# A change to a kernel

A Trainium2 kernel in raw Bass. Each change is traced through the code before it is run; then its result is given, and at the end why.

## The inputs

From the reference program:

~~~python
D_MODEL = 1024
BATCH = 1
SEQ = 256
DEPTH = 2
N_A_LAYERS = DEPTH // 2
N_B_LAYERS = DEPTH - N_A_LAYERS
POOL_WINDOWS = (2, 4, 8, 16)
N_POOL_GROUPS = len(POOL_WINDOWS)
POOL_GROUP = D_MODEL // N_POOL_GROUPS
HEAD_DIM = 128
N_HEADS = D_MODEL // HEAD_DIM
MOBA_BLOCK = 256
MOBA_TOPK = 3
Q_CHUNK = 64
D_FF = ((8 * D_MODEL // 3 + 255) // 256) * 256
ROPE_THETA = 10000.0
EPS = 1e-6
N_SUBLAYERS = 3
N_MOD = 3 * N_SUBLAYERS
MACARON_WEIGHT = 0.5
DEPTH_2 = 1
CHUNK = 64
Q_BLOCK = 128
SSM_WIDTH = 1024
SSM_GROUP = 16
SSM_GROUPS = SSM_WIDTH // SSM_GROUP
SSM_STATE = 64
DT_MIN = 1e-3
DT_MAX = 1e-1
MLA_HEADS = 16
QK_NOPE = 64
QK_ROPE = 32
V_HEAD = 64
Q_LORA = 256
KV_LORA = 256
MLA_WIDTH = MLA_HEADS * V_HEAD
ROPE_BASE = 10000.0
IN_SPLITS = (SSM_WIDTH, SSM_WIDTH, Q_LORA, KV_LORA, QK_ROPE, MLA_WIDTH, D_MODEL, D_MODEL)
IN_WIDTH = sum(IN_SPLITS)
_drawn_inputs = setup_inputs
def setup_inputs(seed=0):
    out = dict(first_inputs(seed))
    for name, value in second_inputs(seed + 1).items():
        if name != "x":
            out[name + "_2"] = value
    return out
def setup_inputs(seed=0):
    import zlib
    import numpy as np
    out = dict(_drawn_inputs(seed))
    spreads = {}
    factors = {'kv_norm': 5.585,
     'k_norm': 8.0,
     'q_norm': 8.0,
     'b_ada_2': 5.838,
     'g_pre_2': 8.0,
     'ssm_log_dt_2': 31.88,
     'ssm_a_re_2': 64.0,
     'ssm_a_im_2': 24.328,
     'ssm_b_re_2': 36.48,
     'ssm_b_im_2': 36.208,
     'ssm_c_re_2': 35.024,
     'ssm_c_im_2': 37.456,
     'b_glu_2': 64.0,
     'g_q_norm_2': 8.0,
     'g_kv_norm_2': 8.0,
     'g_post_2': 64.0}
    for name, (base, spread) in spreads.items():
        noise = np.random.default_rng([zlib.crc32(name.encode()), seed]).standard_normal(out[name].shape)
        drawn = base * np.exp(spread * noise) if base else spread * noise
        out[name] = __import__('jax').numpy.asarray(drawn.astype(out[name].dtype))
    for name, factor in factors.items():
        out[name] = (out[name] * factor).astype(out[name].dtype)
    return out
~~~

## The kernel

This version passes the check below. Parts that the changes do not touch are left out, as marked.

~~~python
from contextlib import ExitStack
import numpy as np
import concourse.bass as bass
from concourse import mybir
F32 = mybir.dt.float32
F32R = mybir.dt.float32r
I32 = mybir.dt.int32
ALU = mybir.AluOpType
ACT = mybir.ActivationFunctionType
AX = mybir.AxisListType.X
P = 128
D = 1024
KT = D // P
T = 256
# ... lines 15 to 18 left out
HEADS_2, QK_2, V_2 = 16, 96, 64
# ... lines 20 to 29 left out
GW = 512
N_G = 46
G_PRE, G_POOL = 4, 1
# ... lines 33 to 67 left out
for _name, _n in [("c", 8), ("c2", 8), ("logdt", 32), ("lr", 32), ("li", 32), ("bias", N_MOD), ("norm_g", 48),
# ... lines 69 to 72 left out
CON, NC_ = {}, 0
for _name, _n in [("eps", 1), ("ident", 128), ("ones", 128), ("rot1", 128), ("rot2", 96), ("cos1", T), ("sin1", T),
                  ("mask", 2 * T), ("cnt", 64), ("invf", 1)]:
    CON[_name] = NC_
    NC_ += _n
POOL_W = (2, 4, 8, 16)
PAD = 16
# ... lines 80 to 90 left out
def build_program(nc, stream, gstream, vecs_d, cons_d, mask2_d, xin, pos_d, ssm_b, ssm_c, out):
    with ExitStack() as ctx:
        def sb(name, shape, dt=F32):
            return ctx.enter_context(nc.sbuf_tensor(name, shape, dt))
        def sem(name):
            return ctx.enter_context(nc.semaphore(name))
        land = sb("land", [P, LAND, WIDTH])
        w_hi = sb("w_hi", [P, RING, WIDTH], F32R)
        w_lo = sb("w_lo", [P, RING, WIDTH], F32R)
        x = sb("x", [P, KT, T])
        x_hi = sb("x_hi", [P, KT, T], F32R)
        x_lo = sb("x_lo", [P, KT, T], F32R)
        a_hi = sb("a_hi", [P, KT, T], F32R)
        a_lo = sb("a_lo", [P, KT, T], F32R)
        h_hi = sb("h_hi", [P, 2, T], F32R)
        h_lo = sb("h_lo", [P, 2, T], F32R)
        vecs = sb("vecs", [P, NV])
        cons = sb("cons", [P, NC_])
        rh = sb("rh", [P, 2 * T])
        base_t = sb("base_t", [P, 2, 32, CH])
        chunk_t = sb("chunk_t", [P, 2, 32, NCH])
        ssm_s = sb("ssm_s", [P, 20, 32])
        coef = sb("coef", [P, 9, 32])
# ... lines 114 to 120 stand in the diff
            v = arena[:, kb * 256:kb * 256 + n]
            names = "abcd"[:len(shape)]
            if len(shape) == 1:
                return v
            kw = {names[i]: shape[i] for i in range(1, len(shape))}
            return v.rearrange(f"p ({' '.join(names)}) -> p {' '.join(names)}", **kw)
        def region_at(col, shape):
            n = int(np.prod(shape))
            v = arena[:, col:col + n]
# ... lines 130 to 132 left out
        rx = region(79, [T])
        g_land = region(0, [2, 8, GW])
        g_acc = region(32, [2, GW])
        silu_b = region(36, [2, T])
        hid = region(38, [2, T])
        kT = region(40, [HEADS_1, T])
        v1 = region(48, [2, D])
        t_buf = region(56, [KT, T])
        qT = region(64, [HEADS_1, T])
        win_h = region(40, [KT, PAD + T])
        win_a = region_at(64 * 256, [KT, PAD + T])
        win_b = region_at(64 * 256 + KT * (PAD + T), [6, PAD + T])
        rope_sq, rope_kn, rope_t = region(56, [2, T]), region(58, [2, T]), region(60, [2, 2, T])
        ws1 = [(region(72, [4, T]), region(76, [2, 384])), (region(32, [4, T]), region(36, [2, 384]))]
        uT = region(0, [KT, T])
        q2 = region(8, [HEADS_2, T])
        k2 = region(24, [HEADS_2, T])
        v2 = region(40, [2, D])
# ... lines 151 to 162 stand in the diff
        zs_t = region(32, [KT, T])
        b_sb = region(40, [2, KT, P])
        mrg = region(48, [KT, T])
        gs_t = region(8, [KT, T])
        cc = region(72, [2, 32, 32])
        c_raw = region(64, [2, 32, 32])
        o_raw = region(8, [KT, T])
        acc4 = ctx.enter_context(nc.psum_tensor("acc4", [P, 4, 512], F32))
        tiles = ctx.enter_context(nc.psum_tensor("tiles", [P, 2, 512], F32))
        nrm = ctx.enter_context(nc.psum_tensor("nrm", [P, 512], F32))
        mods = ctx.enter_context(nc.psum_tensor("mods", [P, 512], F32))
        yT = [acc4[:, n // 2, (n % 2) * T:(n % 2 + 1) * T] for n in range(KT)]
        landed = [sem(f"landed{i}") for i in range(LAND)]
        hi_done = sem("hi_done")
        lo_done = sem("lo_done")
        used = sem("used")
        g_landed = [sem(f"g_landed{i}") for i in range(2)]
        g_step = sem("g_step")
        g_done = sem("g_done")
# ... lines 182 to 187 stand in the diff
        part_done = sem("part_done")
        x_upd = sem("x_upd")
        sq_done, nrm_done, rt_done = sem("sq_done"), sem("nrm_done"), sem("rt_done")
        t_done, xh_done, xl_done = sem("t_done"), sem("xh_done"), sem("xl_done")
        silu_done, hh_done, h_done = sem("silu_done"), sem("hh_done"), sem("h_done")
        dve_s, act_s, pool_s = sem("dve_s"), sem("act_s"), sem("pool_s")
        csilu_done, ang_done, sin_done = sem("csilu_done"), sem("ang_done"), sem("sin_done")
        hread_done, v_done = sem("hread_done"), sem("v_done")
        hsq_done, hs_done, hrt_done = sem("hsq_done"), sem("hs_done"), sem("hrt_done")
        kn_done, hrot_done, rope_done = sem("kn_done"), sem("hrot_done"), sem("rope_done")
        s_done, sm_done, mx_done, ex_done = sem("s_done"), sem("sm_done"), sem("mx_done"), sem("ex_done")
        pn_done, pt_done, pe_done = sem("pn_done"), sem("pt_done"), sem("pe_done")
        af_done, ah_done, al_done = sem("af_done"), sem("ah_done"), sem("al_done")
        lsq_done, lsum_done, lrt_done = sem("lsq_done"), sem("lsum_done"), sem("lrt_done")
        krot_done, kr_done, kb_done = sem("krot_done"), sem("kr_done"), sem("kb_done")
        qrot_done, qrope_done = sem("qrot_done"), sem("qrope_done")
        base_done = sem("base_done")
        tab_done, cc_done = sem("tab_done"), sem("cc_done")
        bu_done, bu_free, zz_done, y_done = sem("bu_done"), sem("bu_free"), sem("zz_done"), sem("y_done")
        yp_done, gel_done, gv_done = sem("yp_done"), sem("gel_done"), sem("gv_done")
        zm_done = sem("zm_done")
        vs_done, zp_done = sem("vs_done"), sem("zp_done")
        fin_done = sem("fin_done")
# ... lines 211 to 219 left out
        def con(name, n):
            return cons[:, CON[name]:CON[name] + n]
        ident, ones = con("ident", P), con("ones", P)
        cos1, sin1 = con("cos1", T), con("sin1", T)
# ... lines 224 to 226 left out
        SPLITS = {0: 1, 1: 2, 2: 3, 3: 4, 4: 5, 5: 6, 6: 7, 7: 8}
# ... lines 228 to 231 left out
        def load_unit(sp, u, slot, i=0):
            if u >= LAND:
                sp.wait_ge(lo_done, i * 12 + (u - LAND + 1))
            sp.dma_start(land[:, slot], stream[i * 12 + u]).then_inc(landed[slot], 16)
        def split_hi(act, u, i=0):
# ... lines 237 to 239 left out
            nc.scalar.copy(w_hi[:, u % RING], land[:, u % LAND]).then_inc(hi_done, 1)
        def split_lo(dve, u, i=0):
            dve.wait_ge(hi_done, i * 12 + (u + 1))
            nc.vector.tensor_tensor(w_lo[:, u % RING], land[:, u % LAND], w_hi[:, u % RING].bitcast(F32),
                                    ALU.subtract).then_inc(lo_done, 1)
        def products(pe, outs, pairs, start=True, stop=True, **kw):
            last = None
            for n, (lh, ll, rh, rl) in enumerate(pairs):
# ... lines 248 to 256 left out
        def _(sp):
            def g_load(b, i=0):
                if b >= 2:
                    sp.wait_ge(g_done, i * 2 + (b - 1))
                sp.dma_start(g_land[:, b % 2], gstream[i * 2 + b]).then_inc(g_landed[b % 2], 16)
            def units(name, n):
                for u in range(UNIT[name], UNIT[name] + n):
                    load_unit(sp, u, u % LAND)
            n_first = CON["ones"] + P
            sp.dma_start(vecs[:], vecs_d).then_inc(vec_in, 16)
            g_load(0)
            sp.dma_start(cons[:, 0:n_first], cons_d[:, 0:n_first]).then_inc(one_in, 16)
            g_load(1)
            sp.dma_start(x[:], xin).then_inc(x_in, 16)
            g_load(2)
            g_load(3)
# ... lines 273 to 278 stand in the diff
                    g_load(b)
                    b += 1
                for u in range(base, base + 5):
                    if not (f == 0 and u < LAND):
                        load_unit(sp, u, u % LAND)
                u = base + 5
                for reps, vector in SEGMENTS[f]:
                    with sp.Fori(0, reps) as i:
                        for m in range(4):
                            if vector and m % 2 == 0:
                                g_load(b + m // 2, i)
                            for s in range(3):
                                load_unit(sp, u + 3 * m + s, (u + 3 * m + s) % LAND, i)
                    u += 12 * reps
                    b += 2 * reps if vector else 0
                load_unit(sp, u, u % LAND)
                if f == 0:
                    g_load(G_PRE + 11)
                    units("pool", 2)
                elif f == 1:
                    units("kv", 16)
                elif f == 2:
                    units("q", 8)
# ... lines 302 to 308 stand in the diff
            sp.wait_ge(kb_done, 1)
            sp.dma_start(c_raw, ssm_c).then_inc(c_in, 16)
            units("zm", 8)
            units("glm", 6)
            wait_tile(sp, att2_tile(7))
            sp.dma_start(b_sb, ssm_b).then_inc(b_in, 16)
            for u in range(UNIT["glm"] + 6, N_UNITS):
                load_unit(sp, u, u % LAND)
            for k in range(KT):
                sp.wait_ge(fin_done, k + 1)
                sp.dma_start(out[:, k], x[:, k]).then_inc(out_st, 16)
            sp.wait_ge(out_st, 16 * KT)
        @block.tensor
        def _(pe):
            def reduce_block(b, i=0):
                pe.wait_ge(g_done, i * 2 + (b + 1))
                for q in range(4):
                    m = nc.tensor.matmul(mods[:, bass.ds(i * 8 + (4 * b + q), 1)],
                                         g_acc[:, b % 2, q * P:(q + 1) * P], ones[:, 0:1], start=True, stop=True)
                m.then_inc(g_red, 1)
            def sum_squares(n):
                if n:
                    pe.wait_ge(rt_done, n)
                for k in range(KT):
                    pe.wait_ge(sq_done, KT * n + k + 1)
                    m = nc.tensor.matmul(nrm[:, 0:T], ones, t_buf[:, k], start=(k == 0), stop=(k == KT - 1))
# ... lines 335 to 344 left out
            def gate_unit(base, j, u, i, first=None):
                pe.wait_ge(lo_done, i * 12 + (u + 1))
                for k in range(KT):
                    if first is not None:
                        pe.wait_ge(xl_done, KT * (first - 1) + k + 1)
                    m = products(pe, tiles[:, j % 2, 0:T], [(*w_tile(u, k * P, P), x_hi[:, k], x_lo[:, k])],
                                 start=(k == 0), stop=(k == KT - 1))
                m.then_inc(used, 1)
            def up_unit(j, u, i):
                pe.wait_ge(lo_done, i * 12 + (u + 1))
                m = products(pe, tiles[:, j % 2, T:2 * T],
                             [(*w_tile(u, k * P, P), x_hi[:, k], x_lo[:, k]) for k in range(KT)])
# ... lines 357 to 367 left out
            def ffn(f, stage):
                base, o0, b = FFN_BASE[f], TILE[f"ffn{f}"], G_FFN[f]
                nd = OWNER[:o0].count("d")
                for j in range(2):
                    wait_bank(pe, o0 + j)
                    gate_unit(base, j, g_unit(base, j), 0, SPLITS[stage] if j == 0 else None)
# ... lines 374 to 377 left out
                if G_FIRST[f]:
                    reduce_block(b)
                    b += 1
                j0 = 2
                for reps, vector in SEGMENTS[f]:
                    with pe.Fori(0, reps) as i:
                        for m in range(4):
# ... lines 385 to 390 left out
                            if vector and m % 2 == 1:
                                reduce_block(b + m // 2, i)
# ... lines 393 to 402 left out
            def head_rot(n):
# ... lines 404 to 407 left out
                nc.tensor.matmul(nrm[:], con("rot1", P), rope_kn, start=True, stop=True).then_inc(hrot_done, 1)
# ... lines 409 to 413 left out
            rot2 = cons[0:QK_2, CON["rot2"]:CON["rot2"] + QK_2]
            def attention(n0, groups, tile, qq, kk, vv, parts, vdim, ws, ready, beside=None):
# ... lines 416 to 426 left out
                for g in range(groups):
# ... lines 428 to 442 left out
                    for h in range(2):
                        head = 2 * g + h
                        if vdim == P:
                            dst = tiles[:, tile(g) % 2, h * T:(h + 1) * T]
                        else:
                            dst = tiles[h * vdim:(h + 1) * vdim, tile(g) % 2, 0:T]
                        nc.tensor.matmul(dst, vv[:, 0, head * vdim:(head + 1) * vdim], pt[:, h, 0:T],
                                         start=True, stop=False)
                        m = nc.tensor.matmul(dst[:, P:T], vv[:, 1, head * vdim:(head + 1) * vdim], pt[:, h, T:T + P],
                                             start=False, stop=True)
                    m.then_inc(part_done, 1)
                    if beside:
                        beside(g)
            pe.wait_ge(one_in, 16)
            reduce_block(0)
            reduce_block(1)
            sum_squares(0)
            for b in range(2, G_PRE):
# ... lines 461 to 467 stand in the diff
                for g in range(2):
                    for n in range(2):
                        o = TILE["pool"] + 4 * q + 2 * g + n
                        k0 = 4 * q + 2 * g
                        wait_bank(pe, o)
                        pe.wait_ge(xl_done, KT * (SPLITS[1] - 1) + k0 + 2)
                        m = products(pe, tiles[:, o % 2, 0:T],
# ... lines 475 to 480 stand in the diff
            for h in range(HEADS_1):
                column_unit(UNIT["kv"] + h, TILE["k"] + h, x_hi, x_lo, xl_done if h == 0 else None,
                            KT * (SPLITS[3] - 1))
                head_steps(0, h)
            for k in range(KT):
                u = UNIT["kv"] + 8 + k
                pe.wait_ge(lo_done, u + 1)
                for tt in range(2):
                    rows = (x_hi[:, k, tt * P:(tt + 1) * P], x_lo[:, k, tt * P:(tt + 1) * P])
# ... lines 490 to 496 left out
            for h in range(HEADS_1):
                column_unit(UNIT["q"] + h, TILE["q"] + h, x_hi, x_lo, xl_done if h == 0 else None, KT * (SPLITS[5] - 1))
# ... lines 499 to 510 left out
            for n in range(4):
                column_unit(UNIT["lat"] + n, TILE["lat"] + n, x_hi, x_lo, xl_done if n == 0 else None,
                            KT * (SPLITS[7] - 1))
            column_unit(UNIT["kr"], TILE["kr"], x_hi, x_lo, n_out=QK_2)
            for n in range(2):
                column_unit(UNIT["u"] + n, TILE["u"] + n, x_hi, x_lo)
# ... lines 517 to 523 left out
            nc.tensor.matmul(acc4[0:QK_2, 2, 0:T], rot2, kr_buf[0:QK_2, 0], start=True, stop=True).then_inc(krot_done, 1)
            for n in range(2, KT):
                column_unit(UNIT["u"] + n, TILE["u"] + n, x_hi, x_lo)
            for n in range(4):
# ... lines 528 to 531 left out
                for pair in range(2):
                    o = TILE["qup"] + 2 * n + pair
                    wait_bank(pe, o)
                    for h in range(2):
                        m = products(pe, tiles[0:QK_2, o % 2, h * T:(h + 1) * T],
                                     [(*w_tile(u, k * 384 + (2 * pair + h) * QK_2, QK_2), a_hi[:, k], a_lo[:, k])
# ... lines 538 to 612 left out
        def _(act):
            chain = [0]
            def link(ins):
                chain[0] += 1
                ins.then_inc(act_s, 1)
                act.wait_ge(act_s, chain[0])
# ... lines 619 to 621 left out
            def squares(n, ready):
                nc.scalar.activation(eps_root, con("eps", 1), ACT.Sqrt)
                for k in range(KT):
                    ready(k)
                    nc.scalar.square(t_buf[:, k], x[:, k]).then_inc(sq_done, 1)
                act.wait_ge(nrm_done, n + 1)
                nc.scalar.activation(rx, nrm[:, 0:T], ACT.Sqrt, bias=con("eps", 1), scale=1.0 / D).then_inc(rt_done, 1)
            def norm_hi(stage):
                n = SPLITS[stage] - 1
                for k in range(KT):
                    act.wait_ge(t_done, KT * n + k + 1)
                    nc.scalar.activation(x_hi[:, k], t_buf[:, k], ACT.Identity,
                                         bias=coef[:, stage, 8 + k:9 + k]).then_inc(xh_done, 1)
# ... lines 635 to 658 left out
            def head_square(n, src):
                if n:
                    act.wait_ge(hs_done, n)
                nc.scalar.square(rope_sq, src).then_inc(hsq_done, 1)
            def head_root(n):
# ... lines 664 to 666 left out
                nc.scalar.activation(rh[:], nrm[:], ACT.Sqrt, bias=con("eps", 1),
# ... lines 668 to 674 left out
            def evacuate(o, src, dst, func=ACT.Copy, **kw):
                wait_tile(act, o)
                nc.scalar.activation(dst, src, func, **kw).then_inc(freed["a"], 1)
            def tile_of(name, n):
                return tiles[:, (TILE[name] + n) % 2, 0:T]
            def exps(n, g, ws, scale):
                sm, pt = ws[g % 2]
                act.wait_ge(mx_done, n + 1)
                for r in range(4):
                    nc.scalar.activation(sm[:, r], sm[:, r], ACT.Exp, bias=att_s[:, g % 2, 4 + r:5 + r], scale=scale,
                                         accum_out=att_s[:, g % 2, 8 + r:9 + r]).then_inc(ex_done, 1)
            def probs_t(n, g, ws, tile):
# ... lines 687 to 690 left out
                nc.scalar.copy(pt, acc4[:, 2:4, 0:384]).then_inc(pe_done, 1)
# ... lines 692 to 694 left out
            act.wait_ge(ang_done, 1)
            link(nc.scalar.activation(ssm_s[:, 1], ssm_s[:, 2], ACT.Exp))
            act.wait_ge(ang_done, 2)
            nc.scalar.activation(ssm_s[:, 5:7], ssm_s[:, 3:5], ACT.Sin).then_inc(sin_done, 1)
            act.wait_ge(one_in, 16)
            squares(0, lambda k: act.wait_ge(x_in, 16))
            for k in range(3):
                split_hi(act, k)
            norm_hi(0)
            ffn(0, 3)
# ... lines 705 to 713 stand in the diff
            norm_hi(2)
            ffn(1, 3)
            split("kv", 0, 4)
            squares(3, lambda k: act.wait_ge(x_upd, KT + k + 1))
            norm_hi(3)
            for h in range(16):
                if h < HEADS_1:
                    evacuate(TILE["k"] + h, tile_of("k", h), kT[:, h])
                head_steps(0, h, TILE["k"], kT)
                split_hi(act, UNIT["kv"] + h + 4)
            act.wait_ge(used, UNIT["ffn2"])
            nc.scalar.copy(v1[:, 0], acc4[:, 0:2].rearrange("p a b -> p (a b)")).then_inc(v_done, 1)
# ... lines 726 to 735 left out
            def att_hi(g):
                wait_tile(act, TILE["att1"] + g)
                nc.scalar.copy(a_hi[:, 2 * g:2 * g + 2],
# ... lines 739 to 767 left out
            evacuate(TILE["kr"], tile_of("kr", 0)[0:QK_2], kr_buf[0:QK_2, 0])
            ahead()
            act.wait_ge(ang_done, 3)
            nc.scalar.activation(rope2[64:96], ang[64:96, 0:2], ACT.Sin).then_inc(sin_done, 1)
            for n in range(KT):
                evacuate(TILE["u"] + n, tile_of("u", n), uT[:, n])
                ahead()
                if n == 1:
                    act.wait_ge(lsum_done, 1)
                    nc.scalar.activation(rh[:], nrm[:], ACT.Sqrt, bias=con("eps", 1), scale=1.0 / 256).then_inc(lrt_done, 1)
                if n == 3:
                    for k in range(4):
                        act.wait_ge(af_done, k + 1)
                        nc.scalar.copy(a_hi[:, k], lat_n[:, k]).then_inc(ah_done, 1)
            for g in range(8):
                o = TILE["qup"] + g
                evacuate(o, tiles[0:QK_2, o % 2].rearrange("p (h t) -> p h t", h=2), q2[0:QK_2, 2 * g:2 * g + 2])
# ... lines 785 to 804 left out
            for n in range(KT):
                act.wait_ge(af_done, 4 + n + 1)
                nc.scalar.copy(a_hi[:, n], t_buf[:, n]).then_inc(ah_done, 1)
# ... lines 808 to 810 left out
            def gelu_hi(f):
                act.wait_ge(gel_done, f + 1)
                nc.scalar.copy(a_hi[:, f], gel[:, f]).then_inc(ah_done, 1)
# ... lines 814 to 829 left out
            for n in range(KT):
                if n >= 2:
                    act.wait_ge(gv_done, n - 1)
                evacuate(TILE["glu"] + 2 * n, tile_of("glu", 2 * n), sig_t[:, n % 2], ACT.Sigmoid,
                         bias=vec("b_glu", 8 + n))
                ahead(2)
                if n >= 1:
                    act.wait_ge(gv_done, n)
                    nc.scalar.copy(x_hi[:, n - 1], gel[:, n - 1]).then_inc(xh_done, 1)
            act.wait_ge(gv_done, KT)
            nc.scalar.copy(x_hi[:, 7], gel[:, 7]).then_inc(xh_done, 1)
            for n in range(KT):
                ahead()
                act.wait_ge(af_done, 12 + n + 1)
                nc.scalar.copy(a_hi[:, n], mrg[:, n]).then_inc(ah_done, 1)
            for n in range(KT):
# ... lines 846 to 848 left out
                nc.scalar.square(t_buf[:, n], o_raw[:, n]).then_inc(sq_done, 1)
            act.wait_ge(nrm_done, 8)
            nc.scalar.activation(rx, nrm[:, 0:T], ACT.Sqrt, bias=con("eps", 1), scale=1.0 / D).then_inc(rt_done, 1)
        @block.vector
        def _(dve):
            chain = [0]
            blocks = [G_PRE]
            V = nc.vector
            def link(ins):
                chain[0] += 1
                ins.then_inc(dve_s, 1)
                dve.wait_ge(dve_s, chain[0])
            def g_part(b, k, vector, i=0):
# ... lines 862 to 868 left out
                else:
                    dve.wait_ge(g_step, i * 14 + (7 * b + k))
                    V.scalar_tensor_tensor(out=acc, in0=rows, scalar=cv, in1=acc, op0=ALU.mult,
                                           op1=ALU.add).then_inc(g_done if k == 7 else g_step, 1)
            def g_block(b):
                for k in range(8):
                    g_part(b, k, "silu")
            def hidden(f, j, i, per):
# ... lines 877 to 886 left out
                V.tensor_tensor(h_lo[:, j % 2], hid[:, j % 2], h_hi[:, j % 2].bitcast(F32),
                                ALU.subtract).then_inc(h_done, 1)
            def gate_coef(stage, col, weight):
                dve.wait_ge(g_red, blocks[0])
                link(V.tensor_tensor(coef[:, stage, 24:32], mods[:, col:col + 8], vec("bias", col, 8), ALU.add))
                if isinstance(weight, float):
                    link(V.tensor_scalar(coef[:, stage, 16:24], coef[:, stage, 24:32], 1.0, weight, ALU.add, ALU.mult))
                else:
                    link(V.scalar_tensor_tensor(out=coef[:, stage, 16:24], in0=coef[:, stage, 24:32], scalar=1.0,
                                                in1=weight, op0=ALU.add, op1=ALU.mult))
            def norm_coef(stage):
                sh, sc, (gname, g0) = STAGE[stage]
                dve.wait_ge(g_red, blocks[0])
                link(V.tensor_tensor(coef[:, stage, 24:32], mods[:, sc:sc + 8], vec("bias", sc, 8), ALU.add))
                link(V.scalar_tensor_tensor(out=coef[:, stage, 0:8], in0=coef[:, stage, 24:32], scalar=1.0,
                                            in1=vec(gname, g0, 8), op0=ALU.add, op1=ALU.mult))
                link(V.tensor_tensor(coef[:, stage, 8:16], mods[:, sh:sh + 8], vec("bias", sh, 8), ALU.add))
            def root(n):
                dve.wait_ge(rt_done, n + 1)
                link(V.reciprocal(rx, rx))
            def norm_t(stage):
                for k in range(KT):
                    V.scalar_tensor_tensor(out=t_buf[:, k], in0=x[:, k], scalar=coef[:, stage, k:k + 1], in1=rx,
                                           op0=ALU.mult, op1=ALU.mult).then_inc(t_done, 1)
# ... lines 911 to 913 left out
            def norm_lo(stage, k):
                n = SPLITS[stage] - 1
                dve.wait_ge(xh_done, KT * n + k + 1)
                dve.wait_ge(t_done, KT * n + k + 1)
                V.scalar_tensor_tensor(out=x_lo[:, k], in0=t_buf[:, k], scalar=coef[:, stage, 8 + k:9 + k],
                                       in1=x_hi[:, k].bitcast(F32), op0=ALU.add, op1=ALU.subtract).then_inc(xl_done, 1)
            def update(k, src, stage, signal):
                V.scalar_tensor_tensor(out=x[:, k], in0=src, scalar=coef[:, stage, 16 + k:17 + k], in1=x[:, k],
                                       op0=ALU.mult, op1=ALU.add).then_inc(signal, 1)
            def ffn(f, stage, pre, gate_col, ahead_units):
# ... lines 924 to 927 left out
                if G_FIRST[f]:
                    g_block(b)
# ... lines 930 to 944 left out
                blocks[0] = b
# ... lines 946 to 950 left out
                for k in range(KT):
                    if k < KT - 2:
                        dve.wait_ge(y_bank, 3 * f + k // 2 + 1)
                    else:
                        dve.wait_ge(used, base + 66)
                    update(k, yT[k], stage, x_upd)
            dve.wait_ge(csilu_done, 1)
            dve.wait_ge(vec_in, 16)
# ... lines 959 to 967 stand in the diff
            split_lo(dve, 1)
            split_lo(dve, 2)
            def rng(name, a, b):
                return range(UNIT[name] + a, UNIT[name] + b)
            def split(units):
# ... lines 973 to 1008 stand in the diff
                if k in (2, 5):
                    split_lo(dve, UNIT["ffn1"] + 1 + k // 5)
            norm_coef(2)
            root(2)
            norm_t(2)
            ffn(1, 2, 3, 64, rng("kv", 0, 4))
            def head_norm(n, raw, weight):
                dve.wait_ge(hrt_done, n + 1)
# ... lines 1017 to 1020 left out
                V.tensor_tensor(rope_t[:, 0], rope_kn, cos1.unsqueeze(1).to_broadcast([P, 2, T]), ALU.mult)
            def head_rope(n, raw):
                dve.wait_ge(hrot_done, n + 1)
                m = V.tensor_tensor(rope_t[:, 1], nrm[:].rearrange("p (h t) -> p h t", h=2),
                                    sin1.unsqueeze(1).to_broadcast([P, 2, T]), ALU.mult)
                m.then_inc(hread_done, 1)
                dve.wait_ge(hread_done, n + 1)
                V.tensor_tensor(raw, rope_t[:, 0], rope_t[:, 1], ALU.add).then_inc(rope_done, 1)
# ... lines 1029 to 1036 left out
            root(3)
# ... lines 1038 to 1046 left out
            def scores_max(n, g, ws):
                sm, pt = ws[g % 2]
                scale = HEAD_DIM ** -0.5 if n < 4 else QK_2 ** -0.5
# ... lines 1050 to 1052 left out
                V.tensor_tensor(sm.rearrange("p (h q) t -> p h (q t)", h=2), acc4[:, 0:2],
                                con("mask", 2 * T).unsqueeze(1).to_broadcast([P, 2, 2 * T]), ALU.add).then_inc(sm_done, 1)
# ... lines 1055 to 1063 left out
            def att_lo(g):
                dve.wait_ge(ah_done, 2 * g + 2)
                V.tensor_tensor(a_lo[:, 2 * g:2 * g + 2], tiles[:, (TILE["att1"] + g) % 2].rearrange("p (h t) -> p h t", h=2),
                                a_hi[:, 2 * g:2 * g + 2].bitcast(F32), ALU.subtract).then_inc(freed["d"], 1)
            norm_coef(5)
            root(4)
# ... lines 1070 to 1099 left out
            def a_part(k, src, ah, signal):
                dve.wait_ge(ah_done, ah)
                V.tensor_tensor(a_lo[:, k], src, a_hi[:, k].bitcast(F32), ALU.subtract).then_inc(signal, 1)
# ... lines 1103 to 1106 left out
            R = slice(64, 96)
            for n in range(KT):
# ... lines 1109 to 1117 left out
                if n == 4:
# ... lines 1119 to 1122 left out
                    V.tensor_tensor(kr_buf[R, 1], kr_buf[R, 1], kr_buf[R, 2], ALU.add).then_inc(kr_done, 1)
# ... lines 1124 to 1128 left out
            def q_rope(g):
# ... lines 1130 to 1136 left out
                V.tensor_tensor(pair, rope_t[0:QK_2, 0], rope_t[0:QK_2, 1], ALU.add).then_inc(qrope_done, 1)
# ... lines 1138 to 1157 left out
            for n in range(KT):
                V.tensor_tensor(t_buf[:, n], ym[:, n], zm[:, n], ALU.mult).then_inc(af_done, 1)
# ... lines 1160 to 1164 left out
            def ssm_step(s):
# ... lines 1166 to 1177 left out
                V.tensor_tensor(v[:, 0], v[:, 0], m0, ALU.add).then_inc(bu_free, 1)
# ... lines 1179 to 1188 left out
            def y_tile(f):
                dve.wait_ge(y_done, 2 * f + 2)
                V.scalar_tensor_tensor(out=gel[:, f], in0=uT[:, f], scalar=vec("ssm_d", f),
                                       in1=nrm[:, (f % 2) * T:(f % 2 + 1) * T], op0=ALU.mult, op1=ALU.add).then_inc(yp_done, 1)
# ... lines 1193 to 1209 left out
            for n in range(KT):
                wait_tile(dve, TILE["glu"] + 2 * n + 1)
                wait_freed(dve, TILE["glu"] + 2 * n)
                V.scalar_tensor_tensor(out=gel[:, n], in0=tiles[:, (TILE["glu"] + 2 * n + 1) % 2, 0:T],
                                       scalar=vec("b_glu", n), in1=sig_t[:, n % 2],                      op0=ALU.add, op1=ALU.mult).then_inc(freed["d"], 1)
# ... lines 1215 to 1217 left out
                if n:
                    dve.wait_ge(xh_done, KT * SPLITS[7] + n)
                    V.tensor_tensor(x_lo[:, n - 1], gel[:, n - 1], x_hi[:, n - 1].bitcast(F32),
                                    ALU.subtract).then_inc(xl_done, 1)
            dve.wait_ge(xh_done, KT * SPLITS[7] + KT)
            V.tensor_tensor(x_lo[:, 7], gel[:, 7], x_hi[:, 7].bitcast(F32), ALU.subtract).then_inc(xl_done, 1)
            for n in range(KT):
# ... lines 1225 to 1227 left out
                V.tensor_tensor(mrg[:, n], mrg[:, n], gel[:, n], ALU.add).then_inc(af_done, 1)
# ... lines 1229 to 1234 left out
            link(V.tensor_tensor(coef[:, 8, 24:32], mods[:, 176:184], vec("bias", 176, 8), ALU.add))
            link(V.tensor_tensor(coef[:, 8, 0:8], coef[:, 8, 24:32], vec("g_post", 0, 8), ALU.mult))
            root(7)
            for k in range(KT):
                link(V.scalar_tensor_tensor(out=t_buf[:, k], in0=o_raw[:, k], scalar=coef[:, 8, k:k + 1], in1=rx,
                                            op0=ALU.mult, op1=ALU.mult))
                V.tensor_tensor(x[:, k], x[:, k], t_buf[:, k], ALU.add).then_inc(fin_done, 1)
        @block.gpsimd
        def _(pool):
            chain = [0]
            G = nc.gpsimd
            def link(ins):
                chain[0] += 1
                ins.then_inc(pool_s, 1)
                pool.wait_ge(pool_s, chain[0])
            def cmul(out_, a, b, tmp, last=None):
                (ar, ai), (br, bi) = a, b
                link(G.tensor_tensor(out_[0], ar, br, ALU.mult))
                link(G.tensor_tensor(tmp, ai, bi, ALU.mult))
                link(G.tensor_tensor(out_[0], out_[0], tmp, ALU.subtract))
                link(G.tensor_tensor(out_[1], ar, bi, ALU.mult))
                link(G.tensor_tensor(tmp, ai, br, ALU.mult))
                m = G.tensor_tensor(out_[1], out_[1], tmp, ALU.add)
# ... lines 1258 to 1261 left out
            def reduce_angle(th, out_s, out_c, tmp, tmp2, tmp3):
                for out_, quarter in ((out_s, 0.0), (out_c, 0.25)):
                    link(G.tensor_scalar(tmp, th, 1.0 / TWO_PI, quarter, ALU.mult, ALU.add))
                    link(G.tensor_scalar(tmp, tmp, 12582912.0, None, ALU.add))
                    link(G.tensor_scalar(tmp, tmp, -12582912.0, None, ALU.add))
                    a = th
                    for part in (-6.28125, -0.0019350051879882812, -(TWO_PI - 6.28125 - 0.0019350051879882812)):
                        link(G.tensor_scalar(tmp3, tmp, part, None, ALU.mult))
                        link(G.tensor_tensor(tmp2, a, tmp3, ALU.add))
                        a = tmp2
                    link(G.tensor_scalar(tmp2, tmp2, quarter * TWO_PI, 3.1415925, ALU.add, ALU.min))
                    link(G.tensor_scalar(out_, tmp2, -3.1415925, None, ALU.max))
# ... lines 1274 to 1277 left out
            G.tensor_tensor(S(2), lr, S(0), ALU.mult).then_inc(ang_done, 1)
            link(G.tensor_tensor(S(7), li, S(0), ALU.mult))
            reduce_angle(S(7), S(4), S(3), S(8), S(9), S(15))
            G.tensor_copy(S(19), S(8)).then_inc(ang_done, 1)
# ... lines 1282 to 1284 left out
            link(G.tensor_scalar(S(10), S(10), -1.0, None, ALU.add))
# ... lines 1286 to 1288 left out
            G.tensor_tensor(S(12), S(12), S(13), ALU.add).then_inc(den_done, 1)
# ... lines 1290 to 1292 left out
            link(G.tensor_tensor(S(13), S(13), S(14), ALU.add))
# ... lines 1294 to 1296 left out
            link(G.tensor_tensor(S(14), S(14), S(15), ALU.subtract))
            link(G.tensor_tensor(S(14), S(14), S(12), ALU.mult))
            p, spare = ssm_s[:, 5:7], [ssm_s[:, 16:18], ssm_s[:, 8:10]]
            tmp = region(40, [32, 16])
            step = 0
            for table, n in ((base_t, CH), (chunk_t, NCH)):
                link(G.memset(table[:, 0, :, 0:1], 1.0))
                link(G.memset(table[:, 1, :, 0:1], 0.0))
                w = 1
                while w < n:
                    cmul([table[:, c, :, w:2 * w] for c in range(2)], [table[:, c, :, 0:w] for c in range(2)],
                         [p[:, c].unsqueeze(2).to_broadcast([P, 32, w]) for c in range(2)], tmp[:, :, 0:w])
# ... lines 1309 to 1324 stand in the diff
            for half in (slice(0, 16), slice(16, 32)):
                fr, fi = (ssm_s[:, n, half].unsqueeze(2).to_broadcast([P, 16, 32]) for n in (13, 14))
                tmp = rh[:].rearrange("p (a b) -> p a b", b=32)
                re, im, cr, ci = c_raw[:, 0, half], c_raw[:, 1, half], cc[:, 0, half], cc[:, 1, half]
                link(G.tensor_tensor(cr, re, fr, ALU.mult))
                link(G.tensor_tensor(tmp, im, fi, ALU.mult))
                link(G.tensor_tensor(cr, cr, tmp, ALU.subtract))
                link(G.tensor_tensor(ci, re, fi, ALU.mult))
                link(G.tensor_tensor(tmp, im, fr, ALU.mult))
                link(G.tensor_tensor(ci, ci, tmp, ALU.add))
# ... lines 1335 to 1340 left out
            def table_step(s):
# ... lines 1342 to 1344 left out
                a = [base_t[:, c, j:j + 2].unsqueeze(2).to_broadcast([P, 2, NCH, CH]) for c in range(2)]
                b = [chunk_t[:, c, j:j + 2].unsqueeze(3).to_broadcast([P, 2, NCH, CH]) for c in range(2)]
# ... lines 1347 to 1351 left out
            for s in range(16):
                v, m1 = ssm_v[s % 2], ssm_m[s % 2][1]
# ... lines 1354 to 1375 left out
def constants():
    c = np.zeros((P, NC_), np.float32)
    put = lambda name, a: c.__setitem__((slice(0, a.shape[0]), slice(CON[name], CON[name] + a.shape[1])), a)
    put("ident", np.eye(P, dtype=np.float32))
    put("ones", np.ones((P, P), np.float32))
    for name, first, half in (("rot1", 0, 64), ("rot2", 64, 16)):
        m = np.zeros((P, P if name == "rot1" else QK_2), np.float32)
# ... lines 1383 to 1388 left out
    ang = (inv[:, None] * pos[None, :]).astype(np.float32)
    put("cos1", np.tile(np.cos(ang), (2, 1)).astype(np.float32))
    put("sin1", np.tile(np.sin(ang), (2, 1)).astype(np.float32))
# ... lines 1392 to 1395 left out
    t = np.arange(PAD)
    put("cnt", np.tile(np.concatenate([1.0 / np.minimum(t + 1, w) for w in POOL_W]).astype(np.float32), (P, 1)))
    inv2 = (10000.0 ** (-np.arange(0, 32, 2, dtype=np.float32) / 32)).astype(np.float32)
    c[64:96, CON["invf"]] = np.tile(inv2, 2)
    c[:, CON["eps"]] = EPS
    return c, mask2
def kernel(**inp):
# ... lines 1403 to 1429 left out
    blocks = lambda w: w.reshape(8, P, -1, GW).transpose(2, 1, 0, 3)
    gstream = np.concatenate([blocks(a["ada_w"][0]), blocks(a["kv_ada_w"]), blocks(a["ada_w"][1]),
                              blocks(a["w_ada_2"][0])])
    bias = np.concatenate([a["ada_b"][0], a["kv_ada_b"], a["ada_b"][1], a["b_ada_2"][0]])
# ... lines 1434 to 1449 left out
    cons, mask2 = constants()
# ... lines 1451 to 1463 left out
~~~

## The check

Each version is built for the chip and then run in the instruction-level simulator with its race detector on. The run must end, and the outputs must be finite and agree with the reference within bounds. A version can fail by a data race, a semaphore race, a deadlock, NaN or inf, wrong values, a read of memory that it has not written, or a refusal by the build. The simulator fills memory that was never written with NaN and refuses most reads of bytes that still belong to an earlier tile. The race detector takes semaphore waits and drains, with what follows from them, as order. Queue order serves between TensorE's matmuls and transposes, except in the row-tile case below; on another engine it does not order a compute instruction's write after an earlier compute instruction's read, whatever the distance. It also counts as data races, when nothing orders them, two engines on one PSUM bank and 32-partition quadrant, reads included; two matmuls from different row tiles of one tiling mode into one bank and quadrant; and two Pool instructions in which different Q7 cores both read or both write the same 16 partitions, the cores being counted from each operand's start partition. A wait on an engine's compute instruction covers its earlier compute instructions. Most reads of SBUF or PSUM bytes last written under another tensor's name are refused, padding included.

## Change 1, to the kernel above

~~~diff
--- before.py
+++ after.py
@@ -114,7 +114,8 @@
         csil = sb("csil", [P, KT])
         eps_root = sb("eps_root", [P, 1])[:]
         att_s = sb("att_s", [P, 2, 16])
-        ssm_m1 = sb("ssm_m1", [P, 2, 2, T])
+        ssm_m1 = sb("ssm_m1", [P, 4, T])
+        rope_tab = sb("rope_tab", [P, 4, T])
         arena = sb("arena", [P, 20480])
         def region(kb, shape):
             n = int(np.prod(shape))
@@ -151,12 +152,12 @@
         ym, zm = region(8, [KT, 2, T])[:, :, 0], region(8, [KT, 2, T])[:, :, 1]
         lat_raw, lat_sq, lat_n = region(64, [4, T]), region(68, [4, T]), region(72, [4, T])
         kr_buf = region(76, [3, T])
-        pos_i = region(78, [T])
-        rope2 = region(56, [2, T])[0:QK_2]
-        ang = region(58, [6, T])
+        rope2 = rope_tab[0:QK_2, 0:2]
+        ang = rope_tab[:, 2:4]
+        pos_i, theta, tmp_a, tmp_b = (ssm_m1[:, n] for n in range(4))
         ws2 = [(region(48, [4, T]), region(52, [2, 384])), (region(56, [4, T]), region(60, [2, 384]))]
         rot_t = [region(64, [2, 2, T]), region(68, [2, 2, T])]
-        ssm_m = [(region(20, [2, T]), region(22, [2, T])), (ssm_m1[:, 0], ssm_m1[:, 1])]
+        ssm_m = [(region(20, [2, T]), region(22, [2, T])), (ssm_m1[:, 0:2], ssm_m1[:, 2:4])]
         sig_t = region(26, [2, T])
         ssm_v = [region(16, [2, 2, T]), region(28, [2, 2, T])]
         gel = region(56, [KT, T])
@@ -182,6 +183,7 @@
         g_red = sem("g_red")
         vec_in, con_in, x_in, pos_in = sem("vec_in"), sem("con_in"), sem("x_in"), sem("pos_in")
         y_bank = sem("y_bank")
+        pw_done, ph_done = sem("pw_done"), sem("ph_done")
         one_in, den_done = sem("one_in"), sem("den_done")
         b_in, c_in, mask_in, out_st = sem("b_in"), sem("c_in"), sem("mask_in"), sem("out_st")
         freed = {"d": sem("freed_d"), "a": sem("freed_a")}
@@ -273,6 +275,7 @@
             sp.dma_start(cons[:, n_first:], cons_d[:, n_first:]).then_inc(con_in, 16)
             for k in range(LAND):
                 load_unit(sp, k, k)
+            sp.dma_start(pos_i[64:96].bitcast(I32), pos_d).then_inc(pos_in, 16)
             for f in range(4):
                 base, b = FFN_BASE[f], G_FFN[f]
                 if G_FIRST[f]:
@@ -302,7 +305,6 @@
                     units("o", 8)
             wait_freed(sp, TILE["att1"] + 3)
             sp.dma_start(con("mask", 2 * T), mask2_d).then_inc(mask_in, 16)
-            sp.dma_start(pos_i[64:96].bitcast(I32), pos_d).then_inc(pos_in, 16)
             for name, n in PHASES[8:13]:
                 units(name, n)
             sp.wait_ge(al_done, 4)
@@ -461,7 +463,6 @@
                 reduce_block(b)
             ffn(0, 0)
             sum_squares(1)
-            reduce_block(G_PRE + 11)
             for q in range(2):
                 u = UNIT["pool"] + q
                 pe.wait_ge(lo_done, u + 1)
@@ -475,6 +476,7 @@
                                      [(*w_tile(u, (2 * g + k) * 256 + n * P, P), x_hi[:, k0 + k], x_lo[:, k0 + k])
                                       for k in range(2)])
                         m.then_inc(used if (g, n) == (1, 1) else part_done, 1)
+            reduce_block(G_PRE + 11)
             sum_squares(2)
             ffn(1, 2)
             sum_squares(3)
@@ -705,9 +707,13 @@
             split("pool", 0, 2)
             split_hi(act, UNIT["ffn1"])
             squares(1, lambda k: act.wait_ge(x_upd, k + 1))
-            for k in range(KT):
-                act.wait_ge(t_done, KT + k + 1)
-                nc.scalar.copy(x_hi[:, k], t_buf[:, k]).then_inc(xh_done, 1)
+            for i, k in enumerate((6, 7, 0, 1, 2, 3, 4, 5)):
+                act.wait_ge(pw_done, i + 1)
+                nc.scalar.activation(win_h[:, k, PAD:], win_h[:, k, PAD:], ACT.Identity,
+                                     bias=coef[:, 1, 8 + k:9 + k]).then_inc(ph_done, 1)
+            for k in range(0, KT, 2):
+                act.wait_ge(t_done, KT + k + 2)
+                nc.scalar.copy(x_hi[:, k:k + 2], t_buf[:, k:k + 2]).then_inc(xh_done, 2)
             for s in range(1, 3):
                 split_hi(act, UNIT["ffn1"] + s)
             squares(2, lambda k: wait_freed(act, TILE["pool"] + k))
@@ -959,9 +965,9 @@
             for b in range(G_PRE):
                 g_block(b)
                 if b == 1:
-                    root(0)
                     dve.wait_ge(den_done, 1)
                     V.reciprocal(ssm_s[:, 12], ssm_s[:, 12]).then_inc(den_done, 1)
+            root(0)
             norm_coef(0)
             split_lo(dve, 0)
             norm_t(0)
@@ -973,36 +979,41 @@
                 for u in units:
                     split_lo(dve, u)
             ffn(0, 0, 3, 16, [*rng("pool", 0, 2), UNIT["ffn1"]])
-            g_block(G_PRE + 11)
-            blocks[0] += 1
+            def pooled_lo(g):
+                dve.wait_ge(t_done, KT + 2 * g + 2)
+                dve.wait_ge(xh_done, KT + 2 * g + 2)
+                V.tensor_tensor(x_lo[:, 2 * g:2 * g + 2], t_buf[:, 2 * g:2 * g + 2],
+                                x_hi[:, 2 * g:2 * g + 2].bitcast(F32), ALU.subtract).then_inc(xl_done, 2)
             norm_coef(1)
             gate_coef(1, 40, vec("pool_scale", 0, 8))
             dve.wait_ge(base_done, 1)
-            link(V.memset(win_h[:, :, 0:PAD], 0.0))
-            link(V.memset(win_a[:, :, 0:PAD], 0.0))
-            link(V.memset(win_b[:, :, 0:PAD], 0.0))
             root(1)
-            for k in range(KT):
-                link(V.scalar_tensor_tensor(out=win_h[:, k, PAD:], in0=x[:, k], scalar=coef[:, 1, k:k + 1], in1=rx,
-                                            op0=ALU.mult, op1=ALU.mult))
-            for k in range(KT):
-                link(V.tensor_scalar(win_h[:, k, PAD:], win_h[:, k, PAD:], coef[:, 1, 8 + k:9 + k], None, ALU.add))
-            for g, w in enumerate(POOL_W):
-                k0 = 2 * g
-                src, dst = win_h[:, k0:k0 + 2], win_a[:, k0:k0 + 2]
-                for level in range(g + 1):
-                    sh = 1 << level
-                    link(V.tensor_tensor(dst[:, :, PAD:], src[:, :, PAD:], src[:, :, PAD - sh:PAD + T - sh], ALU.add))
-                    src, dst = dst, (win_b[:, k0 - 2:k0] if level % 2 == 0 and g else win_a[:, k0:k0 + 2])
-                h2, t2 = win_h[:, k0:k0 + 2], t_buf[:, k0:k0 + 2]
-                link(V.scalar_tensor_tensor(out=t2, in0=src[:, :, PAD:], scalar=1.0 / w, in1=h2[:, :, PAD:],
+            for k in (6, 7, 0, 1, 2, 3, 4, 5):
+                V.scalar_tensor_tensor(out=win_h[:, k, PAD:], in0=x[:, k], scalar=coef[:, 1, k:k + 1], in1=rx,
+                                       op0=ALU.mult, op1=ALU.mult).then_inc(pw_done, 1)
+            window = [win_h[:, 2 * g:2 * g + 2] for g in range(3)]
+            for level in range(3):
+                for g in range(level, 3):
+                    src, sh = window[g], 1 << level
+                    dst = win_b[:, 2 * g - 2:2 * g] if level == 1 else win_a[:, 2 * g:2 * g + 2]
+                    if level == 0:
+                        dve.wait_ge(ph_done, 2 * g + 4)
+                    m = V.tensor_tensor(dst[:, :, PAD:], src[:, :, PAD:], src[:, :, PAD - sh:PAD + T - sh], ALU.add)
+                    window[g] = dst
+                link(m)
+            for g in range(3):
+                h2, t2, src = win_h[:, 2 * g:2 * g + 2], t_buf[:, 2 * g:2 * g + 2], window[g]
+                link(V.scalar_tensor_tensor(out=t2, in0=src[:, :, PAD:], scalar=1.0 / POOL_W[g], in1=h2[:, :, PAD:],
                                             op0=ALU.mult, op1=ALU.subtract))
                 cnt = cons[:, CON["cnt"] + 16 * g:CON["cnt"] + 16 * (g + 1)].unsqueeze(1).to_broadcast([P, 2, 16])
                 link(V.tensor_tensor(t2[:, :, 0:16], src[:, :, PAD:PAD + 16], cnt, ALU.mult))
                 V.tensor_tensor(t2[:, :, 0:16], t2[:, :, 0:16], h2[:, :, PAD:PAD + 16], ALU.subtract).then_inc(t_done, 2)
-                dve.wait_ge(t_done, KT + k0 + 2)
-                dve.wait_ge(xh_done, KT + k0 + 2)
-                V.tensor_tensor(x_lo[:, k0:k0 + 2], t2, x_hi[:, k0:k0 + 2].bitcast(F32), ALU.subtract).then_inc(xl_done, 2)
+                if g:
+                    pooled_lo(g - 1)
+            pooled_lo(2)
+            pooled_lo(3)
+            g_block(G_PRE + 11)
+            blocks[0] += 1
             for k in range(KT):
                 wait_tile(dve, TILE["pool"] + k)
                 update(k, tiles[:, k % 2, 0:T], 1, freed["d"])
@@ -1309,16 +1320,31 @@
                     q = spare[step % 2]
                     cmul([q[:, 0], q[:, 1]], [p[:, 0], p[:, 1]], [p[:, 0], p[:, 1]], tmp[:, 0:2].rearrange("p a b -> p (a b)"))
                     p, w, step = q, 2 * w, step + 1
-            G.memset(tmp[:, 0, 0:1], 0.0).then_inc(base_done, 1)
+            link(G.memset(win_h[:, :, 0:PAD], 0.0))
+            link(G.memset(win_a[:, :, 0:PAD], 0.0))
+            G.memset(win_b[:, :, 0:PAD], 0.0).then_inc(base_done, 1)
             R = slice(64, 96)
             pool.wait_ge(pos_in, 16)
-            pool.wait_ge(xl_done, KT * SPLITS[7])
-            link(G.tensor_copy(ang[R, 2], pos_i[R].bitcast(I32)))
-            link(G.tensor_scalar(ang[R, 3], ang[R, 2], con("invf", 1)[R], None, ALU.mult))
-            reduce_angle(ang[R, 3], ang[R, 1], ang[R, 0], ang[R, 4], ang[R, 5], ang[R, 2])
+            pool.wait_ge(con_in, 16)
+            link(G.tensor_copy(tmp_a[R], pos_i[R].bitcast(I32)))
+            link(G.tensor_scalar(theta[R], tmp_a[R], con("invf", 1)[R], None, ALU.mult))
+            reduce_angle(theta[R], ang[R, 1], ang[R, 0], tmp_a[R], tmp_b[R], pos_i[R])
             link(G.memset(rope2[0:64, 0], 1.0))
             link(G.memset(rope2[0:64, 1], 0.0))
-            G.tensor_copy(ang[R, 5], ang[R, 4]).then_inc(ang_done, 1)
+            G.tensor_copy(tmp_b[R], tmp_a[R]).then_inc(ang_done, 1)
+            src, dst = win_h[:, 6:8], win_a[:, 6:8]
+            pool.wait_ge(ph_done, 2)
+            for level in range(4):
+                sh = 1 << level
+                link(G.tensor_tensor(dst[:, :, PAD:], src[:, :, PAD:], src[:, :, PAD - sh:PAD + T - sh], ALU.add))
+                src, dst = dst, (win_b[:, 4:6] if level % 2 == 0 else win_a[:, 6:8])
+            h2, t2 = win_h[:, 6:8], t_buf[:, 6:8]
+            link(G.tensor_scalar(t2, src[:, :, PAD:], 1.0 / 16, None, ALU.mult))
+            cnt = cons[:, CON["cnt"] + 48:CON["cnt"] + 64].unsqueeze(1).to_broadcast([P, 2, 16])
+            link(G.tensor_tensor(t2[:, :, 0:16], src[:, :, PAD:PAD + 16], cnt, ALU.mult))
+            link(G.tensor_tensor(t2[:, :, 16:], t2[:, :, 16:], h2[:, :, PAD + 16:], ALU.subtract))
+            pool.wait_ge(t_done, KT + 6)
+            G.tensor_tensor(t2[:, :, 0:16], t2[:, :, 0:16], h2[:, :, PAD:PAD + 16], ALU.subtract).then_inc(t_done, 2)
             pool.wait_ge(kr_done, 1)
             G.tensor_copy(k2[64:96], kr_buf[64:96, 1].unsqueeze(1).to_broadcast([32, HEADS_2, T])).then_inc(kb_done, 1)
             pool.wait_ge(c_in, 16)
~~~

### Trace

1. The hunks in order.
- `ssm_m1` becomes [P,4,T] with the same bytes; new tensor `rope_tab` [P,4,T], 4 KiB per partition.
- `rope2` and `ang` move from the arena into `rope_tab`; `pos_i, theta, tmp_a, tmp_b` become rows of `ssm_m1`.
- New semaphores `pw_done`, `ph_done`.
- SP: the `pos_i` load moves ahead of the `f` loop.
- PE: `reduce_block(G_PRE + 11)` (block 15, `mods`) moves after the pool tiles.
- ACT: new bias pass in place on `win_h`; `x_hi` copies go in pairs, `xh_done` +2.
- DVE: `root(0)` moves after the four blocks; `g_block(15)` moves after pooling; pad memsets leave; windows 0 to 2 run level by level; `pooled_lo`.
- Pool: takes the pad memsets, runs the rope angles early, computes window group 3 into `t_buf[:, 6:8]`.

2. Space. Growth is 4 KiB; `LAND`, `RING`, `WIDTH` and `NV` are left out, so the total cannot be formed.

3. Layout in arena columns, with PAD+T = 272. `win_h` is 10240 to 12416, `t_buf` 14336 to 16384, `win_a` 16384 to 18560, `win_b` 18560 to 20192, `rx` starts at 20224. All are disjoint. The Pool scratch `tmp = region(40,[32,16])`, 10240 to 10752, overlaps `win_h[:,0:2]`; its uses are linked before the pad memsets, and DVE writes `win_h` only after `dve.wait_ge(base_done, 1)`.

4. Do the Pool memsets hit live bytes? They run early, during the first FFN. Live then are `g_land` (0 to 8192), `g_acc`, `silu_b`, `hid` (up to 10240), `t_buf` and `rx`, none inside the windows. `base_done` rides on the third memset, after two links, so the DVE reads of the zero pads follow it.

5. Does moving block 15 starve `norm_coef(1)` and `gate_coef(1, 40, ...)`? With GW = 512 each block gives 4 columns, and `ada_w[0]` has 72 columns in 18 blocks. Gate column 40 with 8 entries ends at 47, block 11; shift and scale of stage 1 sit below it. `ffn` sets `blocks[0] = b`, 15 here since the next block is `G_PRE + 11`, and the wait `g_red >= 15` covers blocks 0 to 14, columns 0 to 59. Block 15 (columns 60 to 63) is first needed by `norm_coef(2)`, which waits on `g_red >= blocks[0]`, 16 after the increment.

6. PSUM `mods` bank: can PE write block 15 while DVE reads? The reads in `norm_coef(1)` and `gate_coef(1)` are linked and precede `g_block(15)`, whose last part raises `g_done` to 16; `reduce_block` waits for `g_done >= 16`. The next DVE read waits for `g_red >= 16`. Ordered on both sides.

7. Deadlock around block 15? PE pool tile 2 waits for its bank, freed by DVE `update(0)`, which now comes after `g_block(15)`. That block needs `g_load(15)`, issued by SP after `g_done >= 14`, before `units("pool", 2)`. It may also need `g_acc` slot 1 free (block 13 reduced inside `ffn(0)`); those lines are left out. Nothing printed makes it wait on the pool tiles, and PE reduces block 15 after them, so no cycle forms.

8. `root(0)` later. It waits for `rt_done >= 1`; PE runs `sum_squares(0)` after `reduce_block(0)` and `(1)` only, which need `g_done` 1 and 2. `norm_t(0)` still follows the linked reciprocal.

9. `pw_done` / `ph_done`. DVE writes k in order 6,7,0..5, counts 1 to 8. ACT trip i waits `pw_done >= i+1`, on the same k. `ph_done` 2 covers k = 6,7, the Pool wait. DVE level 0 waits 4, 6, 8 for g = 0,1,2, covering k = (0,1), (2,3), (4,5). The ACT bias `coef[:,1,8+k]` was written by linked ops before the first `pw_done`. Each semaphore has one incrementing engine.

10. DVE levels. Level 0: `win_h` pairs to `win_a[0:2]`, `[2:4]`, `[4:6]`, link on the last. Level 1: g=1 `win_a[2:4]` to `win_b[0:2]`, g=2 `win_a[4:6]` to `win_b[2:4]`, link. Level 2: g=2 `win_b[2:4]` to `win_a[4:6]`; its earlier read at level 1 is covered by that link. Windows are 2, 4, 8, matching `POOL_W`. Pool uses `win_a[6:8]` and `win_b[4:6]`, disjoint from these.

11. Pool group 3. Four linked levels with shifts 1, 2, 4, 8 end with `src = win_b[4:6]`: level 0 writes a, 1 writes b, 2 writes a, 3 writes b. Sum over 16, times 1/16, first 16 columns replaced by `cnt` 48 to 64, then minus `h2`. All operands are SBUF starting at partition 0. Is `t_buf[:, 6:8]` free? PE read it in `sum_squares(1)`, then `nrm_done`, `rt_done` 2, DVE `root(1)`, `pw_done`, `ph_done` 2, Pool: ordered by the chain.

12. `t_done` now has two incrementing engines. It stands at 8 after `norm_t(0)`; DVE raises it to 10, 12, 14; Pool does `pool.wait_ge(t_done, KT + 6)` = 14 and raises it to 16. Could the Pool increment meet a wait for 10, 12 or 14? It is issued only after 14 is seen, so each value has one source. The next increment, `norm_t(2)` to 17, follows `pooled_lo(3)`, which waits for 16.

13. `xh_done` and `xl_done`. ACT waits `t_done` 10, 12, 14, 16 and raises `xh_done` to the same values; `pooled_lo(g)` waits `KT+2g+2` on both. `xl_done` reaches 10, 12, 14, 16, and PE waits `8 + k0 + 2` for k0 = 0, 2, 4, 6. All waited values are reached exactly. `x_hi` overwrite follows FFN0's PE reads through `y_bank`/`used`, the `update`s and `t_done`.

14. Rope angles. `pos_i[64:96]` lands in `ssm_m1[:,0]`, waited by `pos_in`; `invf` and `cnt` lie after `n_first`, covered by the new `con_in` wait. In `reduce_angle`, th = `theta`, tmp = `tmp_a`, tmp2 = `tmp_b`, tmp3 = `pos_i`, all distinct and written before being read; `pos_i` is overwritten after its linked copy. `ang[R,0:2]` is `rope_tab` rows 2,3 and `rope2` rows 0,1, with no overlap. `ang_done` is Pool-only: 1, 2, then 3 here, and ACT waits 3 before Sin. ACT's wait for 2 comes at the start and is met by the second increment in queue order of one engine.

15. The removed `pool.wait_ge(xl_done, KT * SPLITS[7])` likely guarded arena kb 56 to 64 and 78, which these names no longer use. Later writers of `ssm_m1` come after `ang_done` 3 via ACT and Pool order; the SSM lines and the other readers of `rope2` are left out. Pool operands in R all start at partition 64, so the same Q7 cores serve them.

16. Weighing. No printed line yields a fault. The riskiest new access is the Pool write of `t_buf[:, 6:8]` with its `t_done` increment, closed by `pool.wait_ge(t_done, KT + 6)` and `pool.wait_ge(ph_done, 2)`. Residual risks are the extra 4 KiB of SBUF and the unseen `g_part` waits. The version is expected to pass.

Verdict before the run: it passes the check (chance of passing: 72 in 100).

### Result

The version failed with a data race.

~~~text
RaceCondition: Serialization hazard (Pool instruction with Q7 core 4 writing SBUF partitions 64-79 then Pool instruction with Q7 core 0 writing SBUF partitions 64-79): the earlier instruction is Pool instruction #147 and engine Pool is only synchronized with Pool instructions through #146 when the current instruction issues; two Q7 cores both reading, or both writing, the same 16 SBUF partitions at the same time can corrupt data and hang the Pool engine (seen on trn2 hardware). Make the Pool engine wait for the earlier instruction's completion before it issues the current one.
Earlier instruction:
I-12778 :  PL Memset wait:S[pool_s]>=138 out=[dt.float32@arena_set+18560:[[20480, 128], [272, 6], [1, 16]]] mode=Const constant=0  update:S[base_done]++1
Current instruction:
I-12781 :  PL TensorCopy wait:S[con_in]>=16 out=[dt.float32@ssm_m1_set+66048:[[1024, 32], [1, 256]]] in=[dt.int32@ssm_m1_set+65536:[[1024, 32], [1, 256]]]  update:S[pool_s]++1
~~~

## Trying a fix

The earlier instruction is the `win_b` pad memset (272-step, six tiles), which only raises `base_done`. The current one is `G.tensor_copy(tmp_a[R], ...)`. Cores count from the start partition: core 4 serves partitions 64-79 of the memset, core 0 those of the copy. Its waits, `pos_in` and `con_in`, are DMA counts; `pool_s` 138 covers only the memset before, hence #146. The change removed the `xl_done` wait whose chain ran through `base_done`. Pool itself must wait `base_done` 1, keeping the signal that DVE needs. The same slip follows: the `tmp_b[R]` copy raises only `ang_done`, then the partition-0 add into `win_a[:, 6:8]` waits only `ph_done` 2. Pool must wait `ang_done` 3 there. The last `t_done` and `kb_done` increments are covered through `kr_done` and `c_in`.

~~~diff
--- before.py
+++ after.py
@@ -1325,4 +1325,5 @@
             G.memset(win_b[:, :, 0:PAD], 0.0).then_inc(base_done, 1)
             R = slice(64, 96)
+            pool.wait_ge(base_done, 1)
             pool.wait_ge(pos_in, 16)
             pool.wait_ge(con_in, 16)
@@ -1334,4 +1335,5 @@
             G.tensor_copy(tmp_b[R], tmp_a[R]).then_inc(ang_done, 1)
             src, dst = win_h[:, 6:8], win_a[:, 6:8]
+            pool.wait_ge(ang_done, 3)
             pool.wait_ge(ph_done, 2)
             for level in range(4):
~~~

Each new wait names the increment of the instruction just before the switch of start partition, so both core overlaps close. Counts 1 and 3 come from Pool's own earlier instructions, so neither wait can form a cycle. No space or increment changes. The remaining risk is a second fault hidden behind the first, likely in left-out waits around `cnt`, `ssm_m1` or the moved block 15. Chance of passing: 80 in 100.

The patched version passed the check.

The run confirms that the two waits together give an order the check accepts; the patched version was not run on a chip. The first wait cures the reported pair. The second closes a like pair seen in the code, and no run tested it alone. Both keep the early angles and Pool's window group. They give up only the chance for Pool's cores to run across those two boundaries. The printed lines show no further place to mend.

## Why change 1 failed

The deciding rule comes from the check and the message: Q7 cores are counted from each operand's start partition, and two Pool instructions in which different cores both write, or both read, the same 16 partitions need a completion wait between them. That the tensors differ does not matter.

The old kernel also raised `base_done` on an unlinked memset. `pool.wait_ge(xl_done, KT * SPLITS[7])`, a count of 64, protected it, because DVE reaches that count only after `dve.wait_ge(base_done, 1)`.

The message reports corruption and hangs on trn2. The Trainium skill, "GPSIMD Engine Reference", agrees that consecutive Pool instructions are no barrier between cores.

The trace in hindsight. Step 15 closed with "Pool operands in R all start at partition 64, so the same Q7 cores serve them." That compared the R instructions only with each other, not with their 128-partition neighbours. The check's wording on counting cores from the start partition, beside the unlinked `then_inc(base_done, 1)` above `R = slice(64, 96)`, showed the pair.

The same step said the removed `xl_done` wait "guarded arena kb 56 to 64 and 78". It wrongly counted kb 78, which Pool only read, took the rest for the wait's only job and missed the order it gave Pool through DVE. Its claim that later `ssm_m1` writers follow "via ACT and Pool order" leaned in part on queue order, and the printed lines do not settle it.

Step 4 followed `base_done` to DVE alone. Step 11's "All operands are SBUF starting at partition 0" left out the unlinked copy into `tmp_b[R]` just before its adds, a pair that the patched version orders too. The semaphore counts of steps 9, 12 and 13 hold. Step 16's "No printed line yields a fault" was false, and its riskiest access was not the one that failed.

To carry over. When a Pool wait is removed or Pool code is reordered, list every Pool instruction that is not linked, whether it signals another semaphore or none, and compare the start partitions of its operands with those of the Pool instructions that follow before a wait covers it. If different cores would both write, or both read, the same 16 partitions, look for a wait that follows the first one's completion, even when the tensors are different.
